# A change to a kernel

A Trainium2 kernel in Tile. Each change is traced through the code before it is run; then its result is given, and at the end why.

## The inputs

From the reference program:

~~~python
D_MODEL = 1024
BATCH = 1
SEQ = 1024
DEPTH = 2
GRID_W = 64
CTX_LEN = 256
NORM_EPS = 1e-6
NA_HEADS = 4
NA_HEAD_DIM = 64
NA_ROWS = 8
NA_COLS = 16
NA_QCOLS = 16
NA_KCOLS = NA_QCOLS + NA_COLS
NA_WIDTH = NA_HEADS * NA_HEAD_DIM
DF_HEADS = 4
DF_HEAD_DIM = 32
DF_WIDTH = DF_HEADS * 2 * DF_HEAD_DIM
DF_Q_BLOCK = 128
ROPE_BASE = 10000.0
SSM_HEADS = 8
SSM_HEAD_DIM = 64
SSM_D_INNER = SSM_HEADS * SSM_HEAD_DIM
SSM_GROUPS = 2
SSM_STATE = 128
SSM_CONV = 5
SSM_CHUNK = 128
SSM_CONV_DIM = SSM_D_INNER + 2 * SSM_GROUPS * SSM_STATE
D_MIX = NA_WIDTH + DF_WIDTH + SSM_D_INNER
IN_SPLITS = (NA_WIDTH, NA_WIDTH, NA_WIDTH, DF_WIDTH, DF_WIDTH, DF_WIDTH, SSM_D_INNER, SSM_CONV_DIM, 2 * SSM_HEADS)
IN_COLS = sum(IN_SPLITS)
D_FF = 2816
FFN_CONV = 3
kernel_name = 'hymba_style_na_diff_ssd_block'
~~~

The reference program's inputs, by name, type and shape:

~~~text
x: float32 [1, 1024, 1024]
c: float32 [1, 1024]
ctx: float32 [1, 256, 1024]
c_ctx: float32 [1024]
w_ada: float32 [2, 1024, 6144]
b_ada: float32 [2, 6144]
g_mix: float32 [2, 1024]
g_ffn: float32 [2, 1024]
w_in: float32 [2, 1024, 3088]
na_q_gain: float32 [2, 64]
na_k_gain: float32 [2, 64]
na_rpb: float32 [2, 4, 15, 31]
df_q_gain: float32 [2, 32]
df_k_gain: float32 [2, 32]
df_lambda: float32 [2, 4, 32]
df_subln: float32 [2, 64]
ssm_conv_w: float32 [2, 5, 1024]
ssm_conv_b: float32 [2, 1024]
ssm_dt_bias: float32 [2, 2, 8]
ssm_a_log: float32 [2, 2, 8]
ssm_d: float32 [2, 8]
ssm_norm: float32 [2, 512]
w_out: float32 [2, 1024, 1024]
ffn_w_up: float32 [2, 1024, 5632]
ffn_conv_w: float32 [2, 3, 2816]
ffn_conv_b: float32 [2, 2816]
ffn_w_down: float32 [2, 2816, 1024]
~~~

## The kernel

This version passes the check below. Parts that the changes do not touch are left out, as marked.

~~~python
from contextlib import ExitStack
from itertools import chain
import math
import numpy as np
import concourse.bass as bass
import concourse.tile as tile
from concourse import mybir
from concourse._compat import with_exitstack
F32 = mybir.dt.float32
F32R = mybir.dt.float32r
ACTF = mybir.ActivationFunctionType
ALU = mybir.AluOpType
AX = mybir.AxisListType
# ... lines 14 to 16 left out
KT = 8
SEQ = 1024
CTX = 256
T = SEQ + CTX
NL = 2
GRID_W = 64
# ... lines 23 to 25 left out
EB = 5
MARK = lambda *a: None
V_CW = 0
# ... lines 29 to 42 left out
C_ID = 0
C_ONE = 128
C_BD32 = 256
C_BD64 = 384
C_ROPE = 512
C_PI = 640
C_SE = 768
C_PE = 896
C_SI = 1024
# ... lines 52 to 62 left out
def hybrid_kernel(ctx, tc, xin, cc, w_ada, bada, gmf, w_in, w_dt, w_out, w_up, w_dn, vec, cst, rope, nab, out):
    nc = tc.nc
    V, S, G, PE, SP = nc.vector, nc.scalar, nc.gpsimd, nc.tensor, nc.sync
# ... lines 66 to 71 left out
    def act(**kw):
        ins = S.activation(**kw)
        f = kw["func"]
        if f == ACTF.Silu:
            last_silu[0] = ins
            if last_exp[0] is not None:
                tc.add_manual_dep(ins.ins, last_exp[0].ins.name, nosync, reason="table")
        elif f in (ACTF.Exp, ACTF.Ln) and anchor[0] is not None:
            tc.add_manual_dep(ins.ins, anchor[0].ins.name, nosync, reason="table")
            cur_exp[0] = ins
        return ins
# ... lines 83 to 88 left out
    w_p = ctx.enter_context(tc.tile_pool(name="w", bufs=3))
    mm_p = ctx.enter_context(tc.tile_pool(name="mm", bufs=3, space=PSUM))
    ps_p = ctx.enter_context(tc.tile_pool(name="ps", bufs=1, space=PSUM))
    dr = ctx.enter_context(tc.tile_pool(name="dr", bufs=1, space=DRAM))
    def phase(name):
        return tc.tile_pool(name=name, bufs=1, reuse_waits="tile")
    cs = const.tile([128, NCST], F32, name="cs")
    SP.dma_start(out=cs, in_=cst)
    vc = const.tile([128, NL, NV], F32, name="vc")
    SP.dma_start(out=vc, in_=vec)
    ccs = const.tile([128, KT, 2], F32, name="ccs")
    SP.dma_start(out=ccs, in_=cc)
    bad = const.tile([128, NL, 48], F32, name="bad")
    SP.dma_start(out=bad, in_=bada)
    gm = const.tile([128, NL, 2, KT], F32, name="gm")
    SP.dma_start(out=gm, in_=gmf)
    epst = const.tile([128, 1], F32, name="epst")
    V.memset(epst, EPS)
    def C(off, n=128, p=128):
        return cs[0:p, off:off + n]
    def vcol(l, off, n=1):
        return vc[:, l, off:off + n]
    ident = C(C_ID)
# ... lines 112 to 114 left out
    V.tensor_copy(out=sil4[:, :, 0:2], in_=sil)
    V.tensor_tensor(out=sil4[:, :, 2:4], in0=sil, in1=sil4[:, :, 0:2].bitcast(F32), op=ALU.subtract)
# ... lines 117 to 123 left out
    def open_h(nm):
        hp[0] = ExitStack()
        hp[1] = hp[0].enter_context(tc.tile_pool(name=nm, bufs=1, side="right", reuse_waits="tile"))
    def close_h():
        hp[0].close()
    def new_h(ci=None):
        h_p = hp[1]
        for i, (_, n) in enumerate(ALLC):
# ... lines 132 to 136 left out
        ci = t0 // 512
        o = t0 - ALLC[ci][0]
        return hx[k][ci][:, o:o + n]
    def load_raw(src, pool=None):
        w = (pool or w_p).tile([128, 1024], F32, tag="wr", name="wr", bufs=6 if pool else 2)
        SP.dma_start(out=w, in_=src)
        return w
    def load_w(src, eng=None):
        wr = load_raw(src)
        wh = w_p.tile([128, 1024], F32R, tag="wH", name="wH")
        wl = w_p.tile([128, 1024], F32R, tag="wL", name="wL")
        S.copy(out=wh, in_=wr)
        (eng or G).tensor_tensor(out=wl, in0=wr, in1=wh.bitcast(F32), op=ALU.subtract)
        return wh, wl
    def mmt(n=512):
        return mm_p.tile([128, 512], F32, tag="mm", name="mm")
    def pst(tag, bufs):
        return ps_p.tile([128, 512], F32, tag=tag, name=tag, bufs=bufs)
    def split(out_h, out_l, src, eng=None):
        S.copy(out=out_h, in_=src)
        (eng or V).tensor_tensor(out=out_l, in0=src, in1=out_h.bitcast(F32), op=ALU.subtract)
# ... lines 158 to 177 left out
        V.tensor_copy(out=row[0:nr], in_=pa[0:nr, :])
        SP.dma_start(out=ad[0:nr], in_=row[0:nr])
        mrow = const.tile([4, 512], F32, tag="arow", name="mrow").rearrange("p (r c) -> p r c", r=4)
        SP.dma_start(out=mrow[:, 0:nr], in_=ad[0:nr].rearrange("r (k c) -> k r c", k=4))
        pm = pst("t", 2)
# ... lines 183 to 186 left out
        ks = slice(4 * e, 4 * e + 4)
        V.tensor_tensor(out=mods[l][:, s, ks].rearrange("p k r -> p r k"),
                        in0=pm[:, 0:8].rearrange("p (r k) -> p r k", r=2),
                        in1=bad[:, l, s * 8 + 4 * e:s * 8 + 4 * e + 4].unsqueeze(1).to_broadcast([128, 2, 4]),
                        op=ALU.add)
# ... lines 192 to 203 left out
        for _ in range(n):
            next(side[0], None)
    def side_finish():
        for _ in side[0]:
            pass
    def norm_temps(pool):
        tl = lambda nm, n=512: pool.tile([128, n], F32, name=nm)
# ... lines 211 to 222 left out
        c0, n = ALLC[ci]
        w = 1 if c0 >= SEQ else 0
        acc = tmp["acc"][ci][:, :n]
        pm = pst("t", 2)
# ... lines 227 to 238 left out
    def rstd(out, ps, scale, v, t=None):
        act(out=v, in_=ps, func=ACTF.Identity, scale=scale, bias=epst)
        act(out=out, in_=v, func=ACTF.Ln)
        act(out=out, in_=out, func=ACTF.Exp, scale=-0.5)
        if t is not None:
            act(out=t, in_=out, func=ACTF.Square)
            V.scalar_tensor_tensor(out=v, in0=t, scalar=-0.5, in1=v, op0=ALU.mult, op1=ALU.mult)
        else:
            V.scalar_tensor_tensor(out=v, in0=out, scalar=-0.5, in1=v, op0=ALU.mult, op1=ALU.mult)
            V.tensor_tensor(out=v, in0=v, in1=out, op=ALU.mult)
        V.scalar_tensor_tensor(out=out, in0=v, scalar=1.5, in1=out, op0=ALU.add, op1=ALU.mult)
# ... lines 250 to 260 left out
        for c0, n in chunks:
# ... lines 262 to 264 left out
        for c0, n in chunks:
# ... lines 266 to 281 left out
    qkd = [dr.tile([2, 2, 2, 128, T], F32, name=f"qkd{l}") for l in range(NL)]
    nqd = [dr.tile([2, 2, 2, 128, T], F32, name=f"nqd{l}") for l in range(NL)]
    nvd = [dr.tile([T, 256], F32, name=f"nvd{l}") for l in range(NL)]
    ydd = [dr.tile([8, 2, 128, T], F32, name=f"ydd{l}") for l in range(NL)]
# ... lines 286 to 288 left out
    xd = dr.tile([KT, 128, SEQ], F32, name="xd")
    def dfproj(l, dfv, qchunks, lam, gq, gnq, sub, lam_init):
        NT = 10
        with phase(f"dp_{l}") as p:
# ... lines 293 to 307 left out
            def dfqk(iq, b):
                gain = gq if iq == 0 else vcol(l, V_DFK)
                def ev(ps, c0, n):
# ... lines 311 to 323 left out
                    oh, ol = tl("qoh", 2, F32R), tl("qol", 2, F32R)
# ... lines 325 to 336 left out
    def mixer(l):
        full = l == 0
        qchunks = ALLC if full else MAINC
        NT = 10
        ph = ExitStack()
        keep = ph.enter_context(phase(f"keep{l}"))
        dts = keep.tile([128, NT, 16], F32, name="dts")
        la = keep.tile([128, NT, 16], F32, name="la")
        ecs = keep.tile([128, NT, 16], F32, name="ecs")
        lam = keep.tile([128, 1], F32, name="lam")
        gq = keep.tile([128, 1], F32, name="gq")
        gnq = keep.tile([128, 1], F32, name="gnq")
        sub = keep.tile([128, 1], F32, name="sub")
        lam_init = 0.8 - 0.6 * math.exp(-0.3 * l)
        with phase(f"m1_{l}") as p:
            pads = []
            for i in range(2):
                pd = p.tile([128, 1288], F32, name=f"pad{i}")
# ... lines 355 to 357 left out
            def xbc_ev(b):
                pd = pads[b % 2]
# ... lines 360 to 363 left out
            def xbc_conv(b):
                pd = pads[b % 2]
                a = p.tile([128, 1284], F32, tag="cacc", name="cacc", bufs=2)
                cw = V_CW + 5 * b
# ... lines 368 to 387 left out
        da = ExitStack()
        dfv = da.enter_context(phase(f"dfv{l}")).tile([128, NT, 256], F32, name="dfv")
        with phase(f"sw{l}") as sp:
          dte = sp.tile([128, NT, 16], F32, name="dte")
          tot = sp.tile([128, NT, 16], F32, name="tot")
          with phase(f"dtp{l}") as p:
# ... lines 394 to 410 left out
            sm = lambda nm: p.tile([128, NT, 16], F32, name=nm)
# ... lines 412 to 432 left out
            for dst, mf, mb in ((dte, C_SE, C_PE), (ecs, C_PI, C_SI), (tot, C_ONE, None)):
                pm = pst("t", 2)
                PE.matmul(pm[:, 0:160], C(mf), lam2, start=True, stop=True)
                v = pm[:, 0:160].rearrange("p (t c) -> p t c", t=NT)
                if mb is None:
                    act(out=dst, in_=v, func=ACTF.Exp)
                else:
                    act(out=dst[:, :, 0:8], in_=v[:, :, 0:8], func=ACTF.Exp)
                    pm2 = pst("t", 2)
                    PE.matmul(pm2[:, 0:160], C(mb), lam2, start=True, stop=True)
                    v2 = pm2[:, 0:160].rearrange("p (t c) -> p t c", t=NT)
                    act(out=dst[:, :, 8:16], in_=v2[:, :, 8:16], func=ACTF.Exp)
            V.tensor_tensor(out=dte, in0=dte, in1=dts, op=ALU.mult)
          if True:
            p = sp
            MARK(nc, f'sweep{l}')
            ssd_states(l, p, dte, tot, full)
            MARK(nc, f'z{l}')
            silu_tables()
            def zblk(b):
                def ev(ps, c0, n):
                    z = p.tile([128, 512], F32, tag="z", name="z", bufs=2)
                    act(out=z[:, :n], in_=ps, func=ACTF.Silu)
                    SP.dma_start(out=zd[l][b, :, c0:c0 + n], in_=z[:, :n])
                proj(w_in[l, B_Z + b], qchunks, ev)
            for b in range(4):
                zblk(b)
# ... lines 460 to 555 stand in the diff
                V.scalar_tensor_tensor(out=qs, in0=ps, scalar=gain, in1=sq, op0=ALU.mult, op1=ALU.mult)
                if iq == 0 and c0 < SEQ:
                    ohv = oh.rearrange("p (j r c) -> p r j c", j=4, r=8)
                    olv = ol.rearrange("p (j r c) -> p r j c", j=4, r=8)
                    qv = qs.rearrange("p (r j c) -> p r j c", j=4, r=8)
                else:
                    ohv, olv, qv = oh, ol, qs
                S.copy(out=ohv, in_=qv)
                G.tensor_tensor(out=olv, in0=qv, in1=ohv.bitcast(F32), op=ALU.subtract)
                SP.dma_start(out=nqd[l][iq, b, 0, :, c0:c0 + n], in_=oh.bitcast(F32))
                SP.dma_start(out=nqd[l][iq, b, 1, :, c0:c0 + n], in_=ol.bitcast(F32))
            proj(w_in[l, (B_NAQ, B_NAK)[iq] + b], ALLC if iq else qchunks, ev)
        MARK(nc, f'naproj{l}')
        for b in range(2):
            naqk(1, b)
            naqk(0, b)
        def evn(ps, t):
            nv = np_.tile([128, 256], F32, tag="nv", name="nv", bufs=1)
            S.copy(out=nv, in_=ps)
# ... lines 575 to 585 stand in the diff
                for j, (g, n) in enumerate(streams):
                    while done[j] * total <= i * n and done[j] <= n:
                        done[j] += 1
                        if next(g, "end") == "end":
                            done[j] = n + 1
            for g, _ in streams:
                for _ in g:
                    pass
        da.close()
# ... lines 595 to 597 left out
    def bc8(a, c, d):
        return a[:, c, 8 * d:8 * d + 8].unsqueeze(2).to_broadcast([128, 8, 64])
    def ssd_states(l, p, dte, tot, full):
        order = [8, 9] + list(range(8))
        prev = None
        for i, c in enumerate(order):
            ux = p.tile([128, 6, 128], F32, tag="ux", name="ux", bufs=2)
            SP.dma_start(out=ux, in_=ud[l][0:6, :, c * 128:(c + 1) * 128].rearrange("b p t -> p b t"))
            xt = p.tile([128, 512], F32, tag="xt", name="xt", bufs=2)
            bt = p.tile([128, 256], F32, tag="bt", name="bt", bufs=2)
            tp = pst("t", 2)
# ... lines 609 to 613 left out
            tp = pst("t", 2)
# ... lines 615 to 617 left out
            for d in range(2):
# ... lines 619 to 626 left out
                if d == 1:
                    sb = p.tile([128, 512], F32, tag="sb", name="sb", bufs=2)
# ... lines 629 to 641 left out
        for c in range(9, 0, -1):
            sb = p.tile([128, 512], F32, tag="sb", name="sb", bufs=2)
            SP.dma_start(out=sb, in_=std[l][c])
            if prev is not None:
                nxt = p.tile([128, 512], F32, tag="pf", name="pf", bufs=2)
                G.tensor_tensor(out=v8(nxt), in0=v8(prev), in1=bc8(tot, c, 1), op=ALU.mult)
                G.tensor_tensor(out=nxt, in0=nxt, in1=sb, op=ALU.add)
            else:
                nxt = sb
            prev = nxt
            if c - 1 < 8 or full:
                SP.dma_start(out=pvd[l][1, c - 1], in_=nxt)
    def ssd_out(l, p, c, dts, la, ecs):
        def v4(a):
            return a.rearrange("p (h d) -> p h d", h=4)
# ... lines 657 to 662 left out
        ux = p.tile([128, 8, 128], F32, tag="ux", name="ux", bufs=2)
        SP.dma_start(out=ux, in_=ud[l][:, :, t0:t0 + 128].rearrange("b p t -> p b t"))
        xt = p.tile([128, 512], F32, tag="xt", name="xt", bufs=2)
        SP.dma_start(out=xt, in_=xtd[l][c])
        pv = {}
        for d in dirs:
            pv[d] = p.tile([128, 512], F32, tag=f"pv{d}", name="pv", bufs=1)
            SP.dma_start(out=pv[d], in_=pvd[l][d, c])
        xd = []
        for d in range(2):
            t = p.tile([128, 512], F32, tag=f"xd{d}", name="xd", bufs=1)
            G.tensor_tensor(out=v8(t), in0=v8(xt), in1=bc8(dts, c, d), op=ALU.mult)
            xd.append(t)
        pcb = mmt()
        for g in range(2):
            PE.matmul(pcb[:, g * 128:(g + 1) * 128], ux[:, 4 + g], ux[:, 6 + g], start=True, stop=True)
        cbm = []
        for nm, mk in (("cbu", C_PI), ("cbl", C_SI)):
            t = p.tile([128, 2, 128], F32, tag=nm, name=nm, bufs=1)
            V.tensor_tensor(out=t, in0=pcb[:, 0:256].rearrange("p (g i) -> p g i", g=2),
                            in1=C(mk).unsqueeze(1).to_broadcast([128, 2, 128]), op=ALU.mult)
            cbm.append(t)
        Ms = []
        for g in range(2):
            pd = mmt()
            for hh in range(4):
                h = 4 * g + hh
                mf = p.tile([128, 128], F32, tag="mf", name="mf", bufs=6)
                G.tensor_scalar(out=mf, in0=C(C_SE), scalar1=la[:, c, h:h + 1], scalar2=1.0, op0=ALU.mult,
                                op1=ALU.mult)
                PE.matmul(pd[:, hh * 128:(hh + 1) * 128], mf, C(C_PI), start=True, stop=False)
                mb = p.tile([128, 128], F32, tag="mf", name="mb", bufs=6)
                G.tensor_scalar(out=mb, in0=C(C_PE), scalar1=la[:, c, 8 + h:9 + h], scalar2=1.0, op0=ALU.mult,
                                op1=ALU.mult)
                PE.matmul(pd[:, hh * 128:(hh + 1) * 128], mb, C(C_SI), start=False, stop=True)
            mm_ = p.tile([128, 2, 4, 128], F32, tag="M", name="M", bufs=2)
            act(out=mm_[:, 1], in_=v4(pd), func=ACTF.Exp)
            for d in range(2):
                V.tensor_tensor(out=mm_[:, d], in0=mm_[:, 1],
                                in1=cbm[d][:, g].unsqueeze(1).to_broadcast([128, 4, 128]), op=ALU.mult)
            Ms.append(mm_)
        offs = []
        for d in dirs:
            po = mmt()
            for g in range(2):
                PE.matmul(po[:, g * 256:(g + 1) * 256], ux[:, 6 + g], pv[d][:, g * 256:(g + 1) * 256],
                          start=True, stop=True)
            yo = p.tile([128, 512], F32, tag=f"yo{d}", name="yo", bufs=1)
            V.tensor_tensor(out=v8(yo), in0=v8(po), in1=bc8(ecs, c, d), op=ALU.mult)
# ... lines 712 to 717 stand in the diff
                      start=True, stop=False)
            for d in range(2):
                for e in range(2):
                    h = 2 * q + e
                    PE.matmul(py[64 * e:64 * e + 64, q * 128:(q + 1) * 128], xd[d][:, h * 64:(h + 1) * 64],
                              Ms[h // 4][:, d, h % 4], start=False, stop=(d == 1))
        y = p.tile([128, 4, 128], F32, tag="y", name="y", bufs=1)
        zt = p.tile([128, 4, 128], F32, tag="zt", name="zt", bufs=1)
        SP.dma_start(out=zt, in_=zd[l][:, :, t0:t0 + 128].rearrange("b p t -> p b t"))
        for q in range(4):
            V.scalar_tensor_tensor(out=y[:, q], in0=ux[:, q], scalar=vcol(l, V_DSK + q),
                                   in1=py[:, q * 128:(q + 1) * 128], op0=ALU.mult, op1=ALU.add)
        V.tensor_tensor(out=y, in0=y, in1=zt, op=ALU.mult)
        act(out=zt, in_=y, func=ACTF.Square)
        pm = mmt()
        for q in range(4):
            PE.matmul(pm[:, 0:128], C(C_ONE), zt[:, q], start=(q == 0), stop=(q == 3))
        rs = p.tile([128, 128], F32, tag="yrs", name="yrs", bufs=1)
        rv = p.tile([128, 128], F32, tag="yrv", name="yrv", bufs=1)
        rstd(rs, pm[:, 0:128], 1.0 / 512, rv, zt[:, 0])
        for q in range(4):
            V.scalar_tensor_tensor(out=y[:, q], in0=y[:, q], scalar=vcol(l, V_SN + q), in1=rs,
                                   op0=ALU.mult, op1=ALU.mult)
        oh = zt.bitcast(F32R)
        S.copy(out=oh, in_=y)
        G.tensor_tensor(out=y, in0=y, in1=zt, op=ALU.subtract)
# ... lines 744 to 762 stand in the diff
                kk = p.tile([128, T], F32R, tag=f"nk{e}", name="nk")
                for j in range(2):
# ... lines 765 to 849 stand in the diff
        last = l == NL - 1
        with phase(f"ffn{l}") as p:
            pads = [p.tile([128, 1284], F32, name=f"fpad{i}") for i in range(2)]
            for pad in pads:
                for a, b in ((0, 1), (1025, 1027), (1283, 1284)):
                    G.memset(pad[:, a:b], 0.0)
            W = 1282 if full else 1024
            def gate_ev(f):
                pad = pads[f % 2]
                def ev(ps, c0, n):
                    o = 1 + c0 if c0 < SEQ else 1027
                    S.copy(out=pad[:, o:o + n], in_=ps)
                return ev
            def up(f, gate_done=False):
# ... lines 864 to 868 left out
                V.tensor_scalar(out=a[:, :W], in0=pad[:, 0:W], scalar1=vcol(l, fw), scalar2=vcol(l, V_FB + f),
                                op0=ALU.mult, op1=ALU.add)
# ... lines 871 to 886 left out
            def down(f0, hid, fin):
                tmp = None
                if fin and not last:
                    e0 = p.tile([128, T], F32R, tag="gh", name="gh", bufs=3).bitcast(F32)
                    e1 = p.tile([128, T], F32R, tag="gl", name="gl", bufs=3).bitcast(F32)
                    fa = p.tile([128, 1282], F32, tag="fa", name="fa", bufs=1)
                    tmp = dict(acc=[pads[0][:, 0:512], pads[0][:, 512:1024], pads[1][:, 0:256]],
                               sq=[pads[1][:, 256:768], pads[1][:, 768:1280]], rv=fa[:, 0:512],
# ... lines 895 to 899 left out
                for o, (c0, n) in steps:
# ... lines 901 to 913 left out
                    elif fin:
                        ci = c0 // 512
# ... lines 916 to 940 left out
        for ci, (c0, n) in enumerate(chunks):
# ... lines 942 to 964 left out
        for _ in ada_stream(0, range(2), False, p):
            pass
        for c0, n in ALLC[1:]:
# ... lines 968 to 971 left out
        for ci, (c0, n) in enumerate(ALLC):
            for k in range(KT):
                norm_sq(tmp, ci, k, x0[k][:, c0:c0 + n])
        for ci in range(3):
# ... lines 976 to 1017 left out
    rows, wr = 16, 8
# ... lines 1019 to 1048 left out
    naq, nak, nav, dfq, dfk, dfv, sz, xbc, sdt = np.split(g['w_in'], cuts, -1)
# ... lines 1050 to 1062 left out
    for off, nm, n in ((V_NAQ, 'na_q_gain', 64), (V_NAK, 'na_k_gain', 64), (V_DFQ, 'df_q_gain', 32),
                       (V_DFK, 'df_k_gain', 32), (V_SUB, 'df_subln', 64)):
# ... lines 1065 to 1076 left out
def kernel(**inputs):
# ... lines 1078 to 1083 left out
    for name in _INS:
        a = np.ascontiguousarray(lay[name])
        arrays[f"in_{name}_dram"] = a
        args.append(nc.dram_tensor(f"in_{name}_dram", a.shape, mybir.dt.from_np(a.dtype), kind="ExternalInput").ap())
    for i, (shape, dtype) in enumerate(_OUTS):
        dt = mybir.dt.from_np(np.dtype(dtype))
        args.append(nc.dram_tensor(f"out_{i}_dram", shape, dt, kind="ExternalOutput").ap())
# ... lines 1091 to 1094 left out
~~~

## The check

Each version is built for the chip and then run in the instruction-level simulator with its race detector on. The run must end, and the outputs must be finite and agree with the reference within bounds. A version can fail by a data race, a semaphore race, a deadlock, NaN or inf, wrong values, a read of memory that it has not written, or a refusal by the build. The simulator fills memory that was never written with NaN and refuses most reads of bytes that still belong to an earlier tile. Tile gives a tile its slot at its first write; tiles of one tag take their slots in the order in which the code first writes them, while other ready work may be reordered; a deadlock over slots is found when the kernel is built.

## Change 1, to the kernel above

~~~diff
--- before.py
+++ after.py
@@ -460,96 +460,16 @@
                 side_step(2 if l == 0 else 1)
             exp_tables()
             dfproj(l, dfv, qchunks, lam, gq, gnq, sub, lam_init)
-        p = da.enter_context(phase(f"da_{l}"))
-        def df_pair(b):
-            ks = p.tile([128, 4, T], F32R, tag="ks", name="ks")
-            for j in range(4):
-                SP.dma_start(out=ks[32 * j:32 * j + 32].bitcast(F32),
-                             in_=qkd[l][1, b, j // 2].rearrange("(m d) t -> d m t", m=4))
-            groups = [(0, 4), (4, 4)] + ([(8, 2)] if full else [])
-            for g0, gn in groups:
-                po = pst("o", 1)
-                for qi in range(gn):
-                    qt = g0 + qi
-                    qst = p.tile([128, 4, 128], F32R, tag="qst", name="qst", bufs=2)
-                    for j in range(4):
-                        SP.dma_start(out=qst[32 * j:32 * j + 32].bitcast(F32),
-                                     in_=qkd[l][0, b, j % 2, :, qt * 128:qt * 128 + 128]
-                                     .rearrange("(m d) t -> d m t", m=4))
-                    k0, nk = (0, T) if qt < 8 else (SEQ, CTX)
-                    kch = [(c, min(512, nk - c)) for c in range(0, nk, 512)]
-                    ats = []
-                    for hh in range(2):
-                        es = []
-                        sums = p.tile([128, 2], F32, tag="sums", name="sums", bufs=4)
-                        for m in range(2):
-                            mi = hh * 2 + m
-                            e = p.tile([128, T], F32, tag="e", name="e", bufs=EB)
-                            mx = p.tile([128, 4], F32, tag="mx", name="mx", bufs=4)
-                            for ci, (c, n) in enumerate(kch):
-                                s_ = pst("s", 2)[:, :n]
-                                PE.matmul(s_, qst[:, mi],
-                                          ks[:, mi, k0 + c:k0 + c + n], start=True, stop=True)
-                                V.tensor_scalar(out=e[:, c:c + n], in0=s_, scalar1=1.0, scalar2=None,
-                                                op0=ALU.mult, op1=ALU.max, accum_out=mx[:, ci:ci + 1])
-                            nm = p.tile([128, 1], F32, tag="nm", name="nm", bufs=4)
-                            V.tensor_reduce(out=nm, in_=mx[:, 0:len(kch)], axis=AX.X, op=ALU.max, negate=True)
-                            act(out=e[:, 0:nk], in_=e[:, 0:nk], func=ACTF.Exp, bias=nm,
-                                         accum_out=sums[:, m:m + 1])
-                            es.append(e)
-                        V.reciprocal(out=sums, in_=sums)
-                        r1 = p.tile([128, 1], F32, tag="r1", name="r1", bufs=4)
-                        V.tensor_tensor(out=r1, in0=sums[:, 1:2], in1=lam, op=ALU.mult)
-                        G.tensor_scalar(out=es[1][:, 0:nk], in0=es[1][:, 0:nk], scalar1=r1, scalar2=1.0,
-                                        op0=ALU.mult, op1=ALU.mult)
-                        V.scalar_tensor_tensor(out=es[0][:, 0:nk], in0=es[0][:, 0:nk], scalar=sums[:, 0:1],
-                                               in1=es[1][:, 0:nk], op0=ALU.mult, op1=ALU.subtract)
-                        ac = []
-                        for c, n in kch:
-                            at = p.tile([128, n], F32, tag=f"at{n}", name="at", bufs=n // 128)
-                            tp = pst("t", 2)
-                            for i in range(n // 128):
-                                PE.transpose(tp[:, i * 128:(i + 1) * 128],
-                                             es[0][:, c + i * 128:c + (i + 1) * 128], ident)
-                            S.copy(out=at[:, :n], in_=tp[:, :n])
-                            ac.append(at)
-                        ats.append(ac)
-                    nkt = nk // 128
-                    for kt in range(nkt):
-                        for hh in range(2):
-                            hd = 2 * b + hh
-                            PE.matmul(po[64 * hh:64 * hh + 64, qi * 128:(qi + 1) * 128],
-                                      dfv[:, k0 // 128 + kt, hd * 64:(hd + 1) * 64],
-                                      ats[hh][kt // 4][:, (kt % 4) * 128:(kt % 4 + 1) * 128],
-                                      start=(kt == 0), stop=(kt == nkt - 1))
-                    if qi < gn - 1:
-                        yield
-                n = gn * 128
-                c0 = g0 * 128
-                tl = lambda nm, dt=F32: p.tile([128, 512], dt, tag=nm, name=nm, bufs=1)[:, :n]
-                sq, oh = tl("dsq"), tl("doh", F32R)
-                act(out=sq, in_=po[:, :n], func=ACTF.Square)
-                pm = pst("t", 2)[:, :n]
-                PE.matmul(pm, C(C_BD64), sq, start=True, stop=True)
-                rstd(sq, pm, 1.0 / 64, oh.bitcast(F32))
-                V.scalar_tensor_tensor(out=sq, in0=po[:, :n], scalar=sub, in1=sq, op0=ALU.mult, op1=ALU.mult)
-                split(oh, sq, sq, G)
-                SP.dma_start(out=ydd[l][2 + b, 0, :, c0:c0 + n], in_=oh.bitcast(F32))
-                SP.dma_start(out=ydd[l][2 + b, 1, :, c0:c0 + n], in_=sq)
-                yield
-        MARK(nc, f'dfatt{l}')
-        for _ in df_pair(0):
-            pass
         npx = ExitStack()
         np_ = npx.enter_context(phase(f"np_{l}"))
         def naqk(iq, b):
             gain = gnq if iq == 0 else vcol(l, V_NAK)
             def ev(ps, c0, n):
-                tl = lambda nm, dt=F32, bufs=1: np_.tile([128, 512], dt, tag=nm, name=nm, bufs=bufs)[:, :n]
+                tl = lambda nm, dt=F32, bufs=2: np_.tile([128, 512], dt, tag=nm, name=nm, bufs=bufs)[:, :n]
                 qs, ol = tl("aqs"), tl("aqsq", F32R)
                 sq = ol.bitcast(F32)
                 act(out=sq, in_=ps, func=ACTF.Square)
-                pm = mmt()[:, :n]
+                pm = pst("t", 2)[:, :n]
                 PE.matmul(pm, C(C_BD64), sq, start=True, stop=True)
                 oh = tl("aoh", F32R)
                 rstd(sq, pm, 1.0 / 64, oh.bitcast(F32))
@@ -575,11 +495,113 @@
             SP.dma_start(out=nvd[l][t * 128:(t + 1) * 128, :], in_=nv)
         proj_tm([w_in[l, B_NAV], w_in[l, B_NAV + 1]], range(NT), evn)
         npx.close()
+        p = da.enter_context(phase(f"da_{l}"))
+        def df_stream():
+            ks = {}
+            units = [(b, qt, hh) for b in range(2) for qt in range(10 if full else 8) for hh in range(2)]
+            held = {}
+            qst = {}
+            po = {}
+            def load_k(b):
+                t = p.tile([128, 4, T], F32R, tag="ks", name="ks")
+                for j in range(4):
+                    SP.dma_start(out=t[32 * j:32 * j + 32].bitcast(F32),
+                                 in_=qkd[l][1, b, j // 2].rearrange("(m d) t -> d m t", m=4))
+                ks[b] = t
+            def load_q(b, qt):
+                t = p.tile([128, 4, 128], F32R, tag="qst", name="qst", bufs=2)
+                for j in range(4):
+                    SP.dma_start(out=t[32 * j:32 * j + 32].bitcast(F32),
+                                 in_=qkd[l][0, b, j % 2, :, qt * 128:qt * 128 + 128]
+                                 .rearrange("(m d) t -> d m t", m=4))
+                qst[b, qt] = t
+            def keys(qt):
+                k0, nk = (0, T) if qt < 8 else (SEQ, CTX)
+                return k0, nk, [(c, min(512, nk - c)) for c in range(0, nk, 512)]
+            def scores(b, qt, hh):
+                if b not in ks:
+                    load_k(b)
+                if (b, qt) not in qst:
+                    load_q(b, qt)
+                k0, nk, kch = keys(qt)
+                es = []
+                sums = p.tile([128, 2], F32, tag="sums", name="sums", bufs=4)
+                for m in range(2):
+                    mi = hh * 2 + m
+                    e = p.tile([128, T], F32, tag="e", name="e", bufs=EB)
+                    mx = p.tile([128, 4], F32, tag="mx", name="mx", bufs=4)
+                    for ci, (c, n) in enumerate(kch):
+                        s_ = pst("s", 2)[:, :n]
+                        PE.matmul(s_, qst[b, qt][:, mi], ks[b][:, mi, k0 + c:k0 + c + n], start=True, stop=True)
+                        V.tensor_scalar(out=e[:, c:c + n], in0=s_, scalar1=1.0, scalar2=None,
+                                        op0=ALU.mult, op1=ALU.max, accum_out=mx[:, ci:ci + 1])
+                    nm = p.tile([128, 1], F32, tag="nm", name="nm", bufs=4)
+                    V.tensor_reduce(out=nm, in_=mx[:, 0:len(kch)], axis=AX.X, op=ALU.max, negate=True)
+                    act(out=e[:, 0:nk], in_=e[:, 0:nk], func=ACTF.Exp, bias=nm, accum_out=sums[:, m:m + 1])
+                    es.append(e)
+                V.reciprocal(out=sums, in_=sums)
+                r1 = p.tile([128, 1], F32, tag="r1", name="r1", bufs=4)
+                V.tensor_tensor(out=r1, in0=sums[:, 1:2], in1=lam, op=ALU.mult)
+                G.tensor_scalar(out=es[1][:, 0:nk], in0=es[1][:, 0:nk], scalar1=r1, scalar2=1.0,
+                                op0=ALU.mult, op1=ALU.mult)
+                V.scalar_tensor_tensor(out=es[0][:, 0:nk], in0=es[0][:, 0:nk], scalar=sums[:, 0:1],
+                                       in1=es[1][:, 0:nk], op0=ALU.mult, op1=ALU.subtract)
+                held[b, qt, hh] = es[0]
+            def turn(b, qt, hh):
+                k0, nk, kch = keys(qt)
+                e0 = held[b, qt, hh]
+                ac = []
+                for c, n in kch:
+                    at = p.tile([128, n], F32, tag=f"at{n}", name="at", bufs=n // 128)
+                    tp = pst("t", 2)
+                    for i in range(n // 128):
+                        PE.transpose(tp[:, i * 128:(i + 1) * 128], e0[:, c + i * 128:c + (i + 1) * 128], ident)
+                    S.copy(out=at[:, :n], in_=tp[:, :n])
+                    ac.append(at)
+                held[b, qt, hh] = ac
+            def values(b, qt):
+                g0, gn = (qt // 4 * 4, 4) if qt < 8 else (8, 2)
+                qi = qt - g0
+                if qi == 0:
+                    po[b] = pst("o", 1)
+                k0, nk, kch = keys(qt)
+                nkt = nk // 128
+                for kt in range(nkt):
+                    for hh in range(2):
+                        hd = 2 * b + hh
+                        PE.matmul(po[b][64 * hh:64 * hh + 64, qi * 128:(qi + 1) * 128],
+                                  dfv[:, k0 // 128 + kt, hd * 64:(hd + 1) * 64],
+                                  held[b, qt, hh][kt // 4][:, (kt % 4) * 128:(kt % 4 + 1) * 128],
+                                  start=(kt == 0), stop=(kt == nkt - 1))
+                if qi < gn - 1:
+                    return
+                n = gn * 128
+                c0 = g0 * 128
+                pv = po[b][:, :n]
+                tl = lambda nm, dt=F32: p.tile([128, 512], dt, tag=nm, name=nm, bufs=1)[:, :n]
+                sq, oh = tl("dsq"), tl("doh", F32R)
+                act(out=sq, in_=pv, func=ACTF.Square)
+                pm = pst("t", 2)[:, :n]
+                PE.matmul(pm, C(C_BD64), sq, start=True, stop=True)
+                rstd(sq, pm, 1.0 / 64, oh.bitcast(F32))
+                V.scalar_tensor_tensor(out=sq, in0=pv, scalar=sub, in1=sq, op0=ALU.mult, op1=ALU.mult)
+                split(oh, sq, sq, G)
+                SP.dma_start(out=ydd[l][2 + b, 0, :, c0:c0 + n], in_=oh.bitcast(F32))
+                SP.dma_start(out=ydd[l][2 + b, 1, :, c0:c0 + n], in_=sq)
+            for i in range(len(units) + 1):
+                if i < len(units):
+                    scores(*units[i])
+                if i > 0:
+                    b, qt, hh = units[i - 1]
+                    turn(b, qt, hh)
+                    if hh:
+                        values(b, qt)
+                yield
         close_h()
         MARK(nc, f'tail{l}')
         with phase(f"ts{l}") as p1, phase(f"tn{l}") as p2:
-            streams = [(df_pair(1), 10 if full else 8), (ssd_all(l, p1, dts, la, ecs, full), 10 if full else 8),
-                       (natt(l, p2, full), 20 if full else 16)]
+            streams = [(df_stream(), 40 if full else 32), (ssd_all(l, p1, dts, la, ecs, full), 20 if full else 16),
+                       (natt(l, p2, full), 40 if full else 32)]
             total = max(n for _, n in streams)
             done = [0] * len(streams)
             for i in range(total + 2):
@@ -712,6 +734,7 @@
             offs.append(yo)
         if len(offs) == 2:
             G.tensor_tensor(out=offs[0], in0=offs[0], in1=offs[1], op=ALU.add)
+        yield
         py = mmt()
         for q in range(4):
             PE.matmul(py[:, q * 128:(q + 1) * 128], offs[0][:, q * 128:(q + 1) * 128], ident,
@@ -744,19 +767,31 @@
         for e, t in enumerate((zt, y)):
             SP.dma_start(out=ydd[l][4:8, e, :, t0:t0 + 128].rearrange("b p t -> p b t"), in_=t)
     def ssd_all(l, p, dts, la, ecs, full):
+        late = None
         for c in range(10 if full else 8):
-            ssd_out(l, p, c, dts, la, ecs)
+            g = ssd_out(l, p, c, dts, la, ecs)
+            next(g)
             yield
+            if late is not None:
+                next(late, None)
+                yield
+            late = g
+        next(late, None)
     KCOL = [0, 8, 24, 32]
     def natt(l, p, full):
-        vw = p.tile([128, 4, 4, 128], F32, name="vw")
-        vx = p.tile([128, 2, 128], F32, name="vx")
-        for b in range(2):
+        units = [(b, t, e) for b in range(2) for t in range(10 if full else 8) for e in range(2)]
+        kv = {}
+        qs = {}
+        held = {}
+        yt = {}
+        def load_kv(b):
+            vw = p.tile([128, 4, 4, 128], F32, tag="vw", name="vw")
             for w in range(4):
                 for g in range(4):
                     SP.dma_start(out=vw[:, w, g],
                                  in_=nvd[l][:, b * 128:(b + 1) * 128].rearrange("(r c) d -> r c d", c=GRID_W)
                                  [4 * g:4 * g + 4, KCOL[w]:KCOL[w] + 32])
+            vx = p.tile([128, 2, 128], F32, tag="vx", name="vx")
             SP.dma_start(out=vx, in_=nvd[l][SEQ:T, b * 128:(b + 1) * 128].rearrange("(t p) d -> p t d", p=128))
             kst = []
             for e in range(2):
@@ -765,85 +800,111 @@
                     SP.dma_start(out=kk[64 * j:64 * j + 64].bitcast(F32),
                                  in_=nqd[l][1, b, j, 64 * e:64 * e + 64])
                 kst.append(kk)
-            groups = [list(range(0, 4)), list(range(4, 8))] + ([[8, 9]] if full else [])
-            for grp in groups:
-                c0 = grp[0] * 128
-                gw = len(grp) * 128
-                qst = []
+            kv[b] = vw, vx, kst
+        def load_q(b, g):
+            c0, gw = (g * 512, 512) if g < 2 else (SEQ, CTX)
+            qst = []
+            for e in range(2):
+                qk = w_p.tile([128, 2, 512], F32R, tag=("wH", "wL")[e], name="nqs")
+                for i in range(2):
+                    for j in range(2):
+                        SP.dma_start(out=qk[64 * j:64 * j + 64, i, 0:gw].bitcast(F32),
+                                     in_=nqd[l][0, b, i ^ j, 64 * e:64 * e + 64, c0:c0 + gw])
+                qst.append(qk)
+            qs[b, g] = qst
+        def scores(b, t, e):
+            loc = t < 8
+            nk = 640 if loc else 256
+            hd = 2 * b + e
+            if b not in kv:
+                load_kv(b)
+            if (b, t // 4) not in qs:
+                load_q(b, t // 4)
+            q = qs[b, t // 4][e]
+            qo = (t % 4) * 128
+            kk = kv[b][2][e]
+            sb = p.tile([128, 640], F32, tag="nsb", name="nsb", bufs=3)
+            mx = p.tile([128, 2], F32, tag="nmx", name="nmx", bufs=4)
+            if loc:
+                bt = p.tile([128, 384], F32, tag="nbt", name="nbt", bufs=2)
+                SP.dma_start(out=bt, in_=nab[l, hd, t])
+                r0 = 4 * (t // 4)
+                cw = KCOL[t % 4]
+                s1 = pst("s", 2)
+                for i in range(2):
+                    kw = kk[:, 0:SEQ].rearrange("p (r c) -> p r c", c=GRID_W)[:, r0:r0 + 12, cw:cw + 32]
+                    PE.matmul(s1[:, 0:384], q[:, i, qo:qo + 128], kw, start=(i == 0), stop=(i == 1))
+                V.tensor_tensor_reduce(out=sb[:, 0:384], in0=s1[:, 0:384], in1=bt, scale=1.0,
+                                       scalar=-3e38, op0=ALU.add, op1=ALU.max, accum_out=mx[:, 0:1])
+            s2 = pst("s", 2)
+            for i in range(2):
+                PE.matmul(s2[:, 0:256], q[:, i, qo:qo + 128], kk[:, SEQ:T], start=(i == 0), stop=(i == 1))
+            c1 = 384 if loc else 0
+            V.tensor_scalar(out=sb[:, c1:c1 + 256], in0=s2[:, 0:256], scalar1=1.0, scalar2=None,
+                            op0=ALU.mult, op1=ALU.max, accum_out=mx[:, 1:2])
+            nm = p.tile([128, 1], F32, tag="nnm", name="nnm", bufs=4)
+            V.tensor_reduce(out=nm, in_=mx[:, 0 if loc else 1:2], axis=AX.X, op=ALU.max, negate=True)
+            sm = p.tile([128, 1], F32, tag="nsm", name="nsm", bufs=4)
+            act(out=sb[:, 0:nk], in_=sb[:, 0:nk], func=ACTF.Exp, bias=nm, accum_out=sm)
+            V.reciprocal(out=sm, in_=sm)
+            G.tensor_scalar(out=sb[:, 0:nk], in0=sb[:, 0:nk], scalar1=sm, scalar2=1.0, op0=ALU.mult,
+                            op1=ALU.mult)
+            held[b, t, e] = sb
+        def turn(b, t, e):
+            nk = 640 if t < 8 else 256
+            sb = held[b, t, e]
+            pt = p.tile([128, 640], F32, tag="npt", name="npt", bufs=2)
+            for c in range(0, nk, 512):
+                n = min(512, nk - c)
+                tp = pst("t", 2)
+                for i in range(n // 128):
+                    PE.transpose(tp[:, i * 128:(i + 1) * 128], sb[:, c + i * 128:c + (i + 1) * 128], ident)
+                S.copy(out=pt[:, c:c + n], in_=tp[:, :n])
+            held[b, t, e] = pt
+        def values(b, t):
+            loc = t < 8
+            nkt = 5 if loc else 2
+            g, qi = t // 4, t % 4
+            if qi == 0:
+                yt[b, g] = (p.tile([128, 512], F32R, tag="nyh", name="nyh"),
+                            p.tile([128, 512], F32, tag="nyl", name="nyl"))
+            yh, yl = yt[b, g]
+            vw, vx, _ = kv[b]
+            po = mmt()[:, 0:128]
+            for kt in range(nkt):
                 for e in range(2):
-                    qk = w_p.tile([128, 2, 512], F32R, tag=("wH", "wL")[e], name="nqs")
-                    for i in range(2):
-                        for j in range(2):
-                            SP.dma_start(out=qk[64 * j:64 * j + 64, i, 0:gw].bitcast(F32),
-                                         in_=nqd[l][0, b, i ^ j, 64 * e:64 * e + 64, c0:c0 + gw])
-                    qst.append(qk)
-                yh = p.tile([128, 512], F32R, tag="nyh", name="nyh", bufs=1)
-                yl = p.tile([128, 512], F32, tag="nyl", name="nyl", bufs=1)
-                for qi, t in enumerate(grp):
-                    pts = []
-                    loc = t < 8
-                    nk = 640 if loc else 256
-                    for e in range(2):
-                        hd = 2 * b + e
-                        kk = kst[e]
-                        sb = p.tile([128, 640], F32, tag="nsb", name="nsb", bufs=2)
-                        mx = p.tile([128, 2], F32, tag="nmx", name="nmx", bufs=4)
-                        if loc:
-                            bt = p.tile([128, 384], F32, tag="nbt", name="nbt", bufs=2)
-                            SP.dma_start(out=bt, in_=nab[l, hd, t])
-                            r0 = 4 * (t // 4)
-                            cw = KCOL[t % 4]
-                            s1 = mmt()
-                            for i in range(2):
-                                kv = kk[:, 0:SEQ].rearrange("p (r c) -> p r c", c=GRID_W)[:, r0:r0 + 12, cw:cw + 32]
-                                PE.matmul(s1[:, 0:384], qst[e][:, i, qi * 128:(qi + 1) * 128], kv, start=(i == 0), stop=(i == 1))
-                            V.tensor_tensor_reduce(out=sb[:, 0:384], in0=s1[:, 0:384], in1=bt, scale=1.0,
-                                                   scalar=-3e38, op0=ALU.add, op1=ALU.max, accum_out=mx[:, 0:1])
-                        s2 = mmt()
-                        for i in range(2):
-                            PE.matmul(s2[:, 0:256], qst[e][:, i, qi * 128:(qi + 1) * 128], kk[:, SEQ:T], start=(i == 0), stop=(i == 1))
-                        c1 = 384 if loc else 0
-                        V.tensor_scalar(out=sb[:, c1:c1 + 256], in0=s2[:, 0:256], scalar1=1.0, scalar2=None,
-                                        op0=ALU.mult, op1=ALU.max, accum_out=mx[:, 1:2])
-                        nm = p.tile([128, 1], F32, tag="nnm", name="nnm", bufs=4)
-                        V.tensor_reduce(out=nm, in_=mx[:, 0 if loc else 1:2], axis=AX.X, op=ALU.max, negate=True)
-                        sm = p.tile([128, 1], F32, tag="nsm", name="nsm", bufs=4)
-                        act(out=sb[:, 0:nk], in_=sb[:, 0:nk], func=ACTF.Exp, bias=nm, accum_out=sm)
-                        V.reciprocal(out=sm, in_=sm)
-                        G.tensor_scalar(out=sb[:, 0:nk], in0=sb[:, 0:nk], scalar1=sm, scalar2=1.0, op0=ALU.mult,
-                                        op1=ALU.mult)
-                        pt = p.tile([128, 640], F32, tag="npt", name="npt", bufs=2)
-                        for c in range(0, nk, 512):
-                            n = min(512, nk - c)
-                            tp = mmt()
-                            for i in range(n // 128):
-                                PE.transpose(tp[:, i * 128:(i + 1) * 128], sb[:, c + i * 128:c + (i + 1) * 128], ident)
-                            S.copy(out=pt[:, c:c + n], in_=tp[:, :n])
-                        pts.append(pt)
-                    nkt = nk // 128
-                    po = mmt()[:, 0:128]
-                    for kt in range(nkt):
-                        for e in range(2):
-                            hs = slice(64 * e, 64 * e + 64)
-                            if loc and kt < 3:
-                                vv = vw[:, t % 4, t // 4 + kt, hs]
-                            else:
-                                vv = vx[:, kt - (3 if loc else 0), hs]
-                            PE.matmul(po[hs, :], vv, pts[e][:, kt * 128:(kt + 1) * 128],
-                                      start=(kt == 0), stop=(kt == nkt - 1))
-                    if loc:
-                        src = po.rearrange("p (r c) -> p r c", r=8)
-                        oh, ol = [x.rearrange("p (r j c) -> p j r c", j=4, r=8)[:, qi] for x in (yh, yl)]
+                    hs = slice(64 * e, 64 * e + 64)
+                    if loc and kt < 3:
+                        vv = vw[:, qi, g + kt, hs]
                     else:
-                        src = po
-                        oh, ol = [x[:, qi * 128:(qi + 1) * 128] for x in (yh, yl)]
-                    S.copy(out=oh, in_=src)
-                    V.tensor_tensor(out=ol, in0=src, in1=oh.bitcast(F32), op=ALU.subtract)
-                    if qi < len(grp) - 1:
-                        yield
+                        vv = vx[:, kt - (3 if loc else 0), hs]
+                    PE.matmul(po[hs, :], vv, held[b, t, e][:, kt * 128:(kt + 1) * 128],
+                              start=(kt == 0), stop=(kt == nkt - 1))
+            if loc:
+                src = po.rearrange("p (r c) -> p r c", r=8)
+                oh, ol = [x.rearrange("p (r j c) -> p j r c", j=4, r=8)[:, qi] for x in (yh, yl)]
+            else:
+                src = po
+                oh, ol = [x[:, qi * 128:(qi + 1) * 128] for x in (yh, yl)]
+            S.copy(out=oh, in_=src)
+            V.tensor_tensor(out=ol, in0=src, in1=oh.bitcast(F32), op=ALU.subtract)
+            if qi == (3 if loc else 1):
+                c0, gw = (g * 512, 512) if loc else (SEQ, CTX)
                 SP.dma_start(out=ydd[l][b, 0, :, c0:c0 + gw], in_=yh[:, 0:gw].bitcast(F32))
                 SP.dma_start(out=ydd[l][b, 1, :, c0:c0 + gw], in_=yl[:, 0:gw])
-                yield
+        def finish(b, t, e):
+            turn(b, t, e)
+            if e:
+                values(b, t)
+        for i in range(len(units) + 1):
+            swap = i == len(units) // 2
+            if swap:
+                finish(*units[i - 1])
+            if i < len(units):
+                scores(*units[i])
+            if i > 0 and not swap:
+                finish(*units[i - 1])
+            yield
     def ffn(l, xt):
         full = l == 0
         chunks = ALLC if full else MAINC
~~~

### Trace

1. The diff, in order.
 - Hunk 1: `df_pair` and its da phase leave their place before the np phase. naqk temporaries get `bufs=2`, and `pm` moves from `mmt()` to `pst("t", 2)`.
 - Hunk 2: the da phase opens after `npx.close()`. `df_stream` pipelines scores of unit i before turn/values of unit i-1, with tags ks, qst, sums, e, mx, nm, r1, at512, at256, dsq, doh and PSUM tags s, t, o. Stream counts change.
 - Hunk 3: `ssd_out` gains one `yield` between the `offs` work and `py = mmt()`.
 - Hunk 4: `ssd_all` runs the first half of chunk c, then the second half of chunk c-1. `natt` becomes load_kv/load_q/scores/turn/values, its scores in PSUM tag s, its transposes in tag t, `nsb` at 3 buffers, with a swap at the middle.

2. Hunk 1, naqk. `pm = pst("t", 2)[:, :n]` is written by one matmul and read by `rstd`. No tile of tag t is held across an iteration there. PSUM banks are mm 3, t 2, o 1 and s 2, which makes 8 of 2 KiB, the per-partition count the Trainium skill gives under PSUM. The da phase is entered on `da` after np closes, so nesting stays last-in first-out, and da's tiles no longer coexist with np's.

3. `df_stream`, first trips. i=0: scores(0,0,0) loads ks[0] and qst[0,0] and takes two e tiles. i=1: scores(0,0,1) takes two more while es[0] of unit 0 is held. turn(0,0,0) then reads it. Does EB=5 suffice? Live at worst are the held es[0] and the new pair, 3 of 5, and earlier es[1] tiles are read before any later request. It closes.
 - at512: two per unit at nk=1280, four over the pair hh=0,1, against `bufs=n // 128` = 4. at256: one per unit, two over the pair, against 2. `values` is issued right after the second turn, before the next turn, so each release precedes in code the request that needs it.
 - ks has one buffer (phase default). Change of b at full: unit 20 is (1,0,0) and its `load_k(1)` waits for readers of ks[0]. The last of those is scores(0,9,1), issued at i=19, so it comes earlier. turn(0,9,1) at i=20 does not read ks.
 - `po[b] = pst("o", 1)`: the epilogue reading the previous group's tile is issued inside `values` before the next qi==0. Closed.

4. `natt`. At i = len(units)//2 the `swap` branch runs `finish` of the last b=0 unit before `scores` of b=1 loads vw, vx and nk tiles with one buffer each, so vw/vx readers come first. `nsb`: the held one plus the new one is 2 of 3. `npt`: two per pair against 2, both read in `values` before the next turn. `nyh`/`nyl`: one buffer, stored at the last qi before the next qi==0. Shared tag s: each s1, s2 and s_ is consumed by V immediately after and waits for no later-coded instruction. Closed. The query tiles on wH/wL rotate over the w pool's 3 buffers, and their readers are scores issued before the third following load.

5. `ssd_all`, run by hand. c=0: `next(g)` issues the first half of chunk 0; yield; late is None; late = g0. c=1: `next(g)` issues the first half of chunk 1; yield; only then does `next(late, None)` issue the second half of chunk 0. So tiles of chunk 0 that the second half reads stay live while chunk 1's first half asks for the same tags.

6. What does the second half of chunk 0 read? `offs[0]` (tag yo0), `xd[d]` (xd0, xd1), `Ms[h // 4][:, d, h % 4]` (tag M) and ux. Their buffers: `tag=f"yo{d}", name="yo", bufs=1`; `tag=f"xd{d}", name="xd", bufs=1`; `tag="M", name="M", bufs=2`, with two M tiles per chunk (g=0,1); ux `bufs=2`. Therefore xd0, xd1, both M slots and yo0 are all full until chunk 0's py matmuls have run. The ux slots suffice for two chunks.

7. Does that alone stop anything? Chunk 1's `G.tensor_tensor(out=v8(t), ...)` into xd0 simply waits for chunk 0's py matmuls, and the scheduler may take other ready work. The question is whether chunk 0's second half can get what it needs, namely a PSUM slot: `py = mmt()`, tag mm, 3 buffers.

8. Tag mm in code order from chunk 1's first half: pcb1, pd1(g=0), pd1(g=1), po1(d=0) and, if dirs holds two directions, po1(d=1); then py0. Other streams may put a natt `po` between, which changes nothing. First writes of one tag follow code order, so py0 comes after all of these.
 - pcb1: its inputs are ux slots of chunk 1. It is read into cbu/cbl (one buffer each), whose chunk 0 readers lie in chunk 0's first half. Released.
 - pd1(g=0): inputs mf/mb (6 buffers) come from `la`, so it is written. Its reader is `act(out=mm_[:, 1], in_=v4(pd), ...)`, which first-writes a new M tile. Both M slots belong to chunk 0, so the bank stays held.
 - pd1(g=1): the same, second bank held.
 - po1(d=0): takes the third bank. Its reader writes yo0, which chunk 0 holds for `PE.matmul(py[...], offs[0][...], ident, ...)`. Third bank held.
 - po1(d=1), if present, finds no bank; if absent, py0 finds none.

9. The dirs definition stands in lines left out. Does it matter? With one direction, the three banks are the two pd1 and the one po1, and py0 is fourth. With two, po1(d=1) is already blocked ahead of py0. The yo tag is named by d, so if chunks 0 and 1 had different single directions the po1 bank could drain; but `offs` over both directions is summed whenever there are two, and the state loops write backward states for every c-1 below 8 and run both directions over the chunks, so chunks 0 and 1 share directions.

10. The cycle is then: the M slots wait for py0's matmuls; py0 waits for an mm bank; the mm banks wait for the activations that write M and for the yo0 write. No copy or release outside the loop frees a bank, since other streams use mm only for their own short-lived tiles and those come in the same order. Reordering other ready work does not help, as every member of the cycle is blocked by slots.

11. Weighing. The df and natt rewrites close on their counts, and no unwritten read appeared, as each held tile is written before its turn or values. The early half of chunk 1 ahead of the late half of chunk 0, with xd, M and yo still sized for one chunk, forms a slot cycle on any schedule. It should be met while the kernel is built, before any run, as a deadlock.

Verdict before the run: it deadlocks (chance of passing: 6 in 100).

### Result

The version deadlocked.

~~~text
DeadlockException: Deadlock detected!
Tile wr_9507 (needed by I-9508, InstDMACopy from kernel.py::142) is waiting for a slot of tag 'wr' (without tag= or offset=, a tile's tag is its name) of pool 'w' (bufs=2); all of that tag's slots are held by wr_9438, wr_9472.
Tile xd_4490 (needed by I-4491, InstTensorTensor from kernel.py::696) is waiting for a slot of tag 'xd0' of pool 'ts0' (bufs=1); all of that tag's slots are held by xd_4189.
Tile xd_4492 (needed by I-4493, InstTensorTensor from kernel.py::696) is waiting for a slot of tag 'xd1' of pool 'ts0' (bufs=1); all of that tag's slots are held by xd_4191.
Tile ux_5023 (needed by I-5024, InstDMACopy from kernel.py::686) is waiting for a slot of tag 'ux' (without tag= or offset=, a tile's tag is its name) of pool 'ts0' (bufs=2); all of that tag's slots are held by ux_4181, ux_4482.
Tile pv_5029 (needed by I-5030, InstDMACopy from kernel.py::692) is waiting for a slot of tag 'pv1' of pool 'ts0' (bufs=1); all of that tag's slots are held by pv_4488.
Tile zt_5349 (needed by I-5350, InstDMACopy from kernel.py::749) is waiting for a slot of tag 'zt' (without tag= or offset=, a tile's tag is its name) of pool 'ts0' (bufs=1); all of that tag's slots are held by zt_4794.
Tile M_4526 (needed by I-4527, InstActivation from kernel.py::73) is waiting for a slot of tag 'M' (without tag= or offset=, a tile's tag is its name) of pool 'ts0' (bufs=2); all of that tag's slots are held by M_4225, M_4254.
Tile mf_5061 (needed by I-5062, InstTensorScalarPtr from kernel.py::713) is waiting for a slot of tag 'mf' (without tag= or offset=, a tile's tag is its name) of pool 'ts0' (bufs=6); all of that tag's slots are held by mb_5046, mb_5052, mb_5058, mf_5043, mf_5049, mf_5055.
Tile mm_4564 (needed by I-4565, InstMatmult from kernel.py::730) is waiting for a slot of tag 'mm' (without tag= or offset=, a tile's tag is its name) of pool 'mm' (bufs=3); all of that tag's slots are held by mm_4501, mm_4530, mm_4559.
[cut]
~~~

## Trying a fix

Steps 8 to 10 found this. mm_4564 is po1(d=1), blocked by pd1 mm_4501 and mm_4530 and po1(d=0) mm_4559; M_4526, xd_4490 and xd_4492 await chunk 0. Finishing the older chunk before `next(g)` breaks it without the SBUF that deeper tags need.

~~~diff
--- before.py
+++ after.py
@@ -770,10 +770,10 @@
         late = None
         for c in range(10 if full else 8):
+            if late is not None:
+                next(late, None)
+                yield
             g = ssd_out(l, p, c, dts, la, ecs)
             next(g)
             yield
-            if late is not None:
-                next(late, None)
-                yield
             late = g
         next(late, None)
~~~

The two halves stay on separate turns with other streams between them. The last readers of yo0, xd0, xd1 and both M tiles now precede the next chunk's requests, and no mm bank crosses a yield. The stream still needs 20 or 16 calls, and no tile grows. The remaining risk is a fault in the rewritten df or natt stream that the deadlock hid; their printed slot orders close, so a pass is likely. Chance of passing: 88 in 100.

The patched version passed the check.

The run confirms that the deadlock is gone and that the df and natt rewrites and the third nsb buffer pass as they stand; it was not run on a chip. No run tested hunk 1 or 2 alone. The patch cures the fault, keeping the two halves on separate turns, but gives up issuing chunk c's first half ahead of chunk c-1's second. A slot to spare in the cycle could keep that order. By the printed code a second yo0 buffer, or one more M buffer, would already let a bank reach `py`; no run tested either.

## Why change 1 failed

The rule is the given one: tiles of one tag are first written in code order, and a slot returns after its last reader. A later request of a full tag may simply wait for a held tile. It deadlocks only when the held tile's remaining readers themselves wait, here through other slots, for that request or for something behind it. Before the change `ssd_out` ran a chunk from start to end, so the readers of xd, yo and M stood in code ahead of the next chunk's requests for those tags and for mm.

On a chip. The build stops while the instructions are being ordered, so no program exists and nothing reaches a chip.

The trace in hindsight. Steps 5 to 10 decided it, and the message confirms the xd, M and mm holders. No yo line stands in the printed part of the message, so the wait for yo0 is read from the code and from mm_4559, which is still held. Step 9 rested on the left-out `dirs` lines; the message settles it, since a second `po` of the chunk waits, so there are two directions and `po` is blocked ahead of `py`. Step 10 holds: the three banks are held by tiles of the cycle itself, and a release in another stream frees none of them. Step 2's "No tile of tag t is held" rests partly on left-out lines. The patched version leaves the df and natt code as it is and passes, which bears out the closings of steps 3 and 4.

To carry over. When a generator's second half is delayed past the next iteration's first half, count, for every tag read in that second half, the buffers two iterations need. Then follow the shared PSUM tag in code order to see whether the delayed half can still get its bank.
